# A change to a kernel

A Trainium2 kernel in raw Bass. Each change is traced through the code before it is run; then its result is given, and at the end why.

## The inputs

From the reference program:

~~~python
D_MODEL = 1024
BATCH = 1
SEQ = 512
DEPTH = 2
D_ATTN = 512
ATTN_HEADS = 4
ATTN_QK_DIM = 64
ATTN_V_DIM = 128
Q_BLOCK = 128
REL_BUCKETS = 32
REL_MAX_DISTANCE = 128
SUBLN_EPS = 1e-5
D_HYENA = 512
HYENA_ORDER = 2
HYENA_SHORT_CONV = 3
N_DIRS = 2
FILTER_BANDS = 16
FILTER_EMB = 2 * FILTER_BANDS + 1
FILTER_WIDTH = 64
FAST_DECAY_PCT = 0.3
SLOW_DECAY_PCT = 1.5
DECAY_TARGET = 1e-2
NORM_EPS = 1e-6
FILTER_CH = N_DIRS * HYENA_ORDER * D_HYENA
W_IN_COLS = 4 * D_ATTN + 4 * D_HYENA + 2 * D_MODEL
GDN_HEADS = 4
GDN_DK = 128
GDN_DV = 128
GDN_CHUNK = 64
CONV_K = 4
MLA_HEADS = 8
MLA_Q_LORA = 384
MLA_KV_LORA = 256
MLA_NOPE = 128
MLA_ROPE = 64
MLA_DV = 128
ROPE_THETA = 10000.0
LRU_WIDTH = 512
LRU_BLOCKS = 8
LRU_BW = LRU_WIDTH // LRU_BLOCKS
RG_C = 8.0
RMS_EPS = 1e-6
L2_EPS = 1e-6
GDN_WIDTH = GDN_HEADS * GDN_DV
MLA_WIDTH = MLA_HEADS * MLA_DV
MIX_WIDTH = GDN_WIDTH + MLA_WIDTH + LRU_WIDTH
MLA_QK = MLA_NOPE + MLA_ROPE
IN_WIDTH = sum(IN_SPLITS)
def setup_inputs(seed=0):
    out = dict(first_inputs(seed))
    for name, value in second_inputs(seed + 1).items():
        if name != "x":
            out[name + "_2"] = value
    return out
def setup_inputs(seed=0):
    import zlib
    import numpy as np
    out = dict(_drawn_inputs(seed))
    spreads = {}
    factors = {'conv_b': 6.359,
     'flt_b1': 3.507,
     'flt_b2': 2.712,
     'flt_freq': 8.0,
     'norm_gain_2': 8.0,
     'gdn_out_norm_2': 8.0,
     'mla_q_norm_2': 8.0,
     'mla_kv_norm_2': 8.0,
     'lru_conv_b_2': 4.9,
     'lru_b_r_2': 27.911,
     'lru_b_i_2': 8.0,
     'final_norm_2': 26.775}
    for name, (base, spread) in spreads.items():
        noise = np.random.default_rng([zlib.crc32(name.encode()), seed]).standard_normal(out[name].shape)
        drawn = base * np.exp(spread * noise) if base else spread * noise
        out[name] = __import__('jax').numpy.asarray(drawn.astype(out[name].dtype))
    for name, factor in factors.items():
        out[name] = (out[name] * factor).astype(out[name].dtype)
    return out
~~~

## The kernel

This version passes the check below. Parts that the changes do not touch are left out, as marked.

~~~python
import math
from contextlib import ExitStack
import numpy as np
import concourse.bass as bass
from concourse import mybir
ALU = mybir.AluOpType
ACT = mybir.ActivationFunctionType
AX = mybir.AxisListType
F32 = mybir.dt.float32
F32R = mybir.dt.float32r
P = 128
S = 512
D = 1024
KT = D // P
NT = S // P
DEPTH = 2
NCONST = 4
H = 4
# ... lines 19 to 28 left out
CH = 64
# ... lines 30 to 38 left out
LEVELS = [1, 2, 4, 8, 16, 32]
# ... lines 40 to 60 left out
CON, NCON = columns([("ident", P), ("incl", P), ("lvl", len(LEVELS) * CH), ("incl64", CH), ("id64", CH), ("neg", P), ("cos", S), ("sin", S),
# ... lines 62 to 79 left out
TURN_AT = {1: "vN", 2: "kN"}
# ... lines 81 to 84 left out
def psum_plan():
# ... lines 86 to 116 left out
    for l in range(DEPTH):
# ... lines 118 to 127 left out
        for n in range(1, len(LEVELS)):
            jobs += [("P", l, n, tt) for tt in range(NT)] + ([("qr", l, n - 3)] if n >= 3 else [])
            jobs += [(TURN_AT[n], l, tt) for tt in range(NT)] if n in TURN_AT else []
            jobs += [(g, l, n, tt) for tt in range(NT) for g in (("dXT", "dX") if n < len(LEVELS) - 1 else ("dXT",))]
        jobs += [("qr", l, 3)] + [job for pr in range(NT // 2) for job in (("w", l, pr, 0), ("w", l, pr, 1), ("u_", l, 2 * pr), ("u_", l, 2 * pr + 1))]
# ... lines 133 to 148 left out
    per = {"pa": 2, "ph": 2}
    for job in psum_plan():
        g, l, n = job[0], job[1], job[-1]
        if g == "wo2":
            split += [("wo2a", l, m) for m in {0: (0, 1), 1: ()}.get(n, (n,))]
        if g in SPLIT or g in PAIRED and n % 2 == 0:
            split.append(job)
        if g in per and n % per[g] == 0:
            direct.append((job, (g, l, n + per[g] - 1)))
    return split, direct
def load_order():
    at = {job: n for n, job in enumerate(psum_plan())}
    split, direct = weight_chunks()
    at.update({("wo2a", l, j): at["wo2", l, 0 if j == 1 else j] - (0.03 if j == 1 else 0.05) for l in range(DEPTH) for j in range(KT)})
    todo = [(-9, "layer", 0), (-7, "transforms", 0), (-6, "bias rows", 0)]
    todo += [(at[split[n - 4]] + 0.1 if n >= 4 else -10 if n < 2 else -8, "split", n) for n in range(len(split))]
    for n in range(len(direct)):
        todo.append((-5 if n < 2 else at[direct[n - 2][1]] + 0.2, "direct", n))
    for l in range(DEPTH):
        todo += [(at["flt", l, 0, 3, 1] + 0.3, "filter weights", l), (at["u", l, 9] + 0.3, "park", l),
                 (at["iy", l, 0, 3] + 0.3, "unpark", l),
                 (at["iy", l, 1, 3] + 0.3, "bias", l), (at["os", l, H - 1] + 0.3, "x in", f"A{l}"),
                 (at["ps", l] + 0.3, "x out", f"A{l}"), (at["mo", l, MH - 1] + 0.4, "x in", f"B{l}")]
        if l:
            todo += [(at["os", l - 1, H - 1] + 0.4, "layer", l), (at["wo2", l - 1, KT - 1] + 0.3, "x out", f"B{l - 1}")]
    todo += [(at["ps", DEPTH - 1] + 0.2, "gate blocks", 0), (at["mo", 0, MH - 1] + 0.3, "gate blocks", 1)]
    return [what for _, *what in sorted(todo)]
NORMS = {"A0": 0, "A1": 1, "B0": 2, "B1": 3, "F": 4}
LV = len(LEVELS)
STEPS = {
    "post_acc": (DEPTH, KT - 1), "wo_x": (DEPTH, KT), "post_root": (DEPTH,), "post_inv": (DEPTH,), "norm_sum": (DEPTH,),
    "norm_root": (5,), "norm_inv": (5,), "gains": (), "sq_acc": (DEPTH,), "ones": (), "sel": (), "gc_rows": (DEPTH,), "g_sig": (DEPTH,), "g_col": (DEPTH,), "row_hi": (DEPTH, 2), "l2_rows": (DEPTH,), "g_raw": (DEPTH,), "relb": (H,), "onehot": (), "sq": (3, KT), "h": (5, KT), "h_hi": (8, KT), "h_lo": (4, KT // 2), "h_lo_odd": (4, KT // 2), "h_rest": (4, KT),
    "post": (DEPTH, KT), "x": (DEPTH, KT // 2), "x_odd": (DEPTH, KT // 2),
    "lam_sums": (DEPTH, 2), "lam_exp": (DEPTH,), "uc_mid": (DEPTH, 12),
    "lmax": (DEPTH, H, NT, 2), "exp": (DEPTH, H, NT, 2), "w": (DEPTH, H, NT), "o_sq": (DEPTH, H), "ya": (DEPTH, H),
    "mlp_arg": (DEPTH, 3), "mlp_sb": (DEPTH, 3), "decay": (DEPTH, ORDERS, 4), "pq1": (DEPTH, ORDERS, 4),
# ... lines 185 to 191 stand in the diff
    "XT0": (DEPTH, NT), "Mt": (DEPTH, NT), "Mt_next": (DEPTH, LV - 2, NT), "state0": (DEPTH,), "on_sq": (DEPTH, H),
    "cq_sq": (DEPTH, 5), "cq_norm": (DEPTH, 3), "ckv_norm": (DEPTH, 2), "cq_hi": (DEPTH, 3), "cq_lo": (DEPTH, 3), "ckv_hi": (DEPTH, 2), "ckv_lo": (DEPTH, 2), "qr_rot": (DEPTH, 4), "qr_sb": (DEPTH, 4),
    "oc_hi": (DEPTH, 4), "oc_rest": (DEPTH, 4), "oa_hi": (DEPTH, 4), "oa_rest": (DEPTH, 4), "wo2_half": (DEPTH, KT),
    "kr_hi": (DEPTH,), "kr_lo": (DEPTH,), "qr_hi": (DEPTH, MH), "qr_lo": (DEPTH, MH), "mmax": (DEPTH, MH, NT), "mp": (DEPTH, MH, NT), "mixed": (DEPTH, 12),
}
def program(nc, t):
    ctx = ExitStack()
    with ctx:
        def sb(name, shape):
            return ctx.enter_context(nc.sbuf_tensor(name, shape, F32))
        def sem(name):
            return ctx.enter_context(nc.semaphore(name))
        h_hi = sb("h_hi", [P, KT, S])
        h_lo = sb("h_lo", [P, KT, S])
        wraw = sb("wraw", [P, 2, CHUNK])
        w_hi = sb("w_hi", [P, 2, CHUNK])
        w_lo = sb("w_lo", [P, 2, CHUNK])
        wdir = sb("wdir", [P, 2, CHUNK])
        con = sb("con", [P, NCON])
        colA = sb("colA", [P, DEPTH, NCOL_A])
        colB = sb("colB", [P, DEPTH, NCOL_B])
        ones = sb("ones", [P, P])
        rs = sb("rs", [P, S])
        tmp = sb("tmp", [P, 2, S])
        small = sb("small", [P, 64])
        cols = sb("cols", [P, 40])
        lamv = sb("lamv", [P, 4, 64])
        mlpw = sb("mlpw", [FW, 2 * FW + DIRS * FW])
        mlpc = sb("mlpc", [DIRS * FW, 4])
        heads = sb("heads", [P, DEPTH, 2, H])
        sel = sb("sel", [P, SEL])
        relb = sb("relb", [2 * BUCKETS, H])
        banks = [ctx.enter_context(nc.psum_tensor(f"bank{i}", [P, 512], F32)) for i in range(8)]
        ARENA = 31424
        with nc.sbuf_tensor("arena", [P, ARENA], F32) as arena:
            pass
# ... lines 228 to 276 left out
        rb = region([("oa", 2048), ("oc", 2048), ("mq", 1536), ("mkv", 1024), ("kr", 512), ("v", 2048), ("lt", 2048),
                     ("kbe", 2048), ("XT", 2048), ("X", 2048), ("q", 2048), ("k", 2048), ("qg", 2048), ("at", 2048),
                     ("Pm", 2048), ("Mt", 2048), ("spare", 1536), ("gN", 64), ("egl", H * NC_), ("gP", 64)])
# ... lines 280 to 286 left out
        X, XT = view(rb, "X", 4, H, CH), view(rb, "XT", 4, H, CH)
        Pm, Mt = view(rb, "Pm", 4, H, CH), view(rb, "Mt", 4, H, CH)
        kbe, kg, vb = view(rb, "kbe", 4, H, P), view(rb, "k", 4, H, P), view(rb, "q", 4, H, P)
        wT, uB = view(rb, "Pm", 4, 2, H, CH), view(rb, "Mt", 4, H, P)
        st = view(rb, "X", 2, H, P)
        vnew = arena[:, rb["X"] + 1024:rb["X"] + 2048].rearrange("p (b g c) -> p b g c", b=4, g=2)
# ... lines 293 to 295 left out
        graw = arena[0:GATES, rb["kbe"]:rb["kbe"] + S]
        g_x, g_y, g_s, g_s2, g_acc, g_neg, g_rest, g_exp = (
            arena[:, rb["kbe"] + S + 16 * n:rb["kbe"] + S + 16 * n + 16] for n in range(8))
        g_scale = arena[:, rb["kbe"] + S + 128:rb["kbe"] + S + 128 + H]
        g_wide = arena[:, rb["kbe"] + S + 160:rb["kbe"] + S + 160 + NT * QUAD].rearrange("p (t m) -> p t m", t=NT)
        l2row = rs[:, :]
        qr = view(rb, "v", 4, S)
        qn, kn = view({"qn": rb["lt"]}, "qn", MH, S), view({"kn": rb["XT"]}, "kn", MH, S)
# ... lines 304 to 309 left out
        lu, lr, li, la, lbb = (view(rb, n, 4, S) for n in ("lt", "XT", "X", "qg", "at"))
# ... lines 311 to 321 left out
        oa_hi = typed("oa_hi", rb["X"], 4 * S).rearrange("p (h s) -> p h s", h=4)
# ... lines 323 to 334 left out
        gP = view(rb, "gP", 64)
        gpair = gP.rearrange("p (t r n) -> p t r n", t=NT, r=4)
        kpair, vpair = ([arena[:, at:at + 1024].rearrange("p (k h i) -> p k h i", k=NC_, h=2) for at in ats]
                        for ats in ((rb["XT"] + 1024, rb["X"] + 1024), (rb["oa"], rb["oa"] + 1024)))
# ... lines 339 to 344 left out
        def bh(a, n=H):
            return a.unsqueeze(1).broadcast_to([P, n, CH])
# ... lines 347 to 394 left out
        def up(name, *index):
            raised[name] += 1
            assert raised[name] == count(name, *index), (name, index)
            return steps[name]
        def after(name, *index):
            return steps[name], count(name, *index)
        def bank(*job):
            return banks[PLACE[job][0]]
        def filled(*job):
            return bank_full[PLACE[job][0]]
        def full(*job):
            return bank_full[PLACE[job][0]], PLACE[job][1]
        def release(*job):
            return bank_read[PLACE[job][0]]
        def read(*job):
            return bank_read[PLACE[job][0]], PLACE[job][1]
# ... lines 411 to 491 left out
        def _(pe):
# ... lines 493 to 550 left out
            def token_sums(job, tiles):
                ps = take(*job)
                for n, (src, other, at, waits) in enumerate(tiles):
                    for wait in waits:
                        pe.wait_ge(*after(*wait))
                    wide_ = other.shape[-1]
                    for tt in range(NT):
                        ins = mm(ps[:, 4 * tt + at:4 * tt + at + wide_], src[:, tt * P:(tt + 1) * P], other,
                                 start=n == 0 and tt == 0, stop=n == len(tiles) - 1 and tt == NT - 1)
                ins.then_inc(filled(*job), 1)
            def spread(job, col, *wait):
                ps = take(*job)
                pe.wait_ge(*after(*wait))
                for tt in range(NT):
                    ins = mm(ps[:, tt * P:(tt + 1) * P], col[:, tt:tt + 1].broadcast_to([P, P]), ident, start=True, stop=True)
# ... lines 566 to 738 left out
            for l in range(DEPTH):
# ... lines 740 to 767 left out
                def broadcast(ps, group, n, which):
                    count_ = (4, 4 * H)[n]
                    quad = slice(QUAD * group, QUAD * group + count_)
                    return mm(ps[:, 0:S], sel[quad, which:which + 1].bitcast(F32R).broadcast_to([count_, P]),
# ... lines 772 to 881 left out
                for tt in range(NT):
                    ps = take("X0", l, tt)
                    pe.wait_ge(*after("XT0", l, tt))
                    for h in range(H):
                        for c in halves:
                            ins = mm(ps[c, h * CH:(h + 1) * CH], XT[c, tt, h, :], id64[c, :], start=True, stop=True)
                    ins.then_inc(filled("X0", l, tt), 1)
                for n in range(1, len(LEVELS)):
                    for tt in range(NT):
                        ps = take("P", l, n, tt)
                        pe.wait_ge(*(after("Mt", l, tt) if n == 1 else after("Mt_next", l, n - 2, tt)))
                        pe.wait_ge(*(read("dX", l, n - 1, tt) if n > 1 else read("X0", l, tt)))
                        for h in range(H):
                            for c in halves:
                                ins = mm(ps[c, h * CH:(h + 1) * CH], Mt[c, tt, h, :], X[c, tt, h, :], start=True, stop=True)
                        ins.then_inc(filled("P", l, n, tt), 1)
                    if n >= 3:
                        tile("qr", n - 3)
                    if n in TURN_AT:
                        natural(TURN_AT[n], {"kN": kpair, "vN": vpair}[TURN_AT[n]])
                    for tt in range(NT):
                        pe.wait_ge(*read("P", l, n, tt))
                        pe.wait_ge(*(read("dXT", l, n - 1, tt) if n > 1 else after("XT0", l, tt)))
                        ps = take("dXT", l, n, tt)
                        for h in range(H):
                            for c in halves:
                                ins = mm(ps[c, h * CH:(h + 1) * CH], Pm[c, tt, h, :], XT[c, tt, h, :], start=True, stop=True)
                        ins.then_inc(filled("dXT", l, n, tt), 1)
                        if n < len(LEVELS) - 1:
                            ps = take("dX", l, n, tt)
                            for h in range(H):
                                for c in halves:
                                    ins = mm(ps[c, h * CH:(h + 1) * CH], XT[c, tt, h, :], Pm[c, tt, h, :],
                                             start=True, stop=True)
                            ins.then_inc(filled("dX", l, n, tt), 1)
                tile("qr", 3)
# ... lines 918 to 930 stand in the diff
                        ps = take("u_", l, tt)
                        for h in range(H):
                            for c in halves:
                                ins = mm(ps[c, h * P:(h + 1) * P], XT[c, tt, h, :], vb[c, tt, h, :], start=True, stop=True)
                        ins.then_inc(filled("u_", l, tt), 1)
                pe.wait_ge(*read("u_", l, NT - 1))
                pe.wait_ge(*after("qg", l, H - 1))
                pe.wait_ge(*read("qk", l, NT - 1))
                for ck in range(NC_):
                    tt, off = ck // 2, CH * (ck % 2)
                    c = ck % 2
                    pairs = [(g, p, part) for g in range(2) for p, part in enumerate(halves)]
                    pe.wait_ge(*(read("su", l, ck - 1, 1) if ck else after("state0", l)))
                    ps = take("vn", l, ck)
                    for g, p, part in pairs:
                        ins = mm(ps[part, g * P:(g + 1) * P], wT[:, tt, p, 2 * c + g, :], st[:, ck % 2, 2 * g + p, :],
                                 start=True, stop=True)
                    ins.then_inc(filled("vn", l, ck), 1)
                    tile("qn", ck)
                    out = [take("oc", l, ck, p) for p in range(2)]
                    for g, p, part in pairs:
                        mm(out[p][:, g * CH:(g + 1) * CH], st[:, ck % 2, 2 * g + p, :], qg[:, 2 * g + p, ck * CH:(ck + 1) * CH],
                           start=g == 0, stop=False)
                    pe.wait_ge(*read("vn", l, ck))
                    if ck < NC_ - 1:
                        new = [take("su", l, ck, p) for p in range(2)]
                        for g, p, part in pairs:
                            ins = mm(new[p][:, g * P:(g + 1) * P], kg[part, tt, 2 * c + g, :], vnew[part, ck % 4, g, :],
                                     start=True, stop=True)
                            if g == 1:
                                ins.then_inc(filled("su", l, ck, p), 1)
                    for g, p, part in pairs:
                        ins = mm(out[p][:, g * CH:(g + 1) * CH], vnew[part, ck % 4, g, :], dtm[part, tt, 2 * c + g, :],
                                 start=False, stop=g == 1)
                        if g == 1:
                            ins.then_inc(filled("oc", l, ck, p), 1)
# ... lines 967 to 1051 left out
        def _(act):
            a = nc.scalar.activation
            steps_done = [0]
            def link(ins):
                steps_done[0] += 1
                ins.then_inc(act_step, 1)
                act.wait_ge(act_step, steps_done[0])
            act.dma_start(onehot_raw, t["onehot"]).then_inc(bias_in, 16)
            act.dma_start(relb[:, :], t["rel_bias"]).then_inc(bias_in, 16)
            def split_weights(n):
                act.wait_ge(raw_in[n % 2], 16 * (n // 2 + 1))
                f = chunk_size(split[n])
                a(w_hi[:, n % 2, 0:f].bitcast(F32R), wraw[:, n % 2, 0:f], ACT.Copy).then_inc(hi_done, 1)
# ... lines 1065 to 1079 left out
            def parts_hi(ph, src, wait):
                for k in range(KT):
# ... lines 1082 to 1084 left out
                    a(h_hi[:, k, :].bitcast(F32R), src[:, k, :], ACT.Copy).then_inc(up("h_hi", PARTS[ph], k), 1)
# ... lines 1086 to 1110 left out
            def keep_bias(which):
                for n in which:
                    h, half = n // 2, n % 2
                    act.wait_ge(*full("bias", h, half))
                    a(wide[:, h, half * 512:half * 512 + 512], bank("bias", h, half)[:, :], ACT.Copy).then_inc(release("bias", h, half), 1)
            keep_bias(range(4))
            for l in range(DEPTH):
# ... lines 1118 to 1120 left out
                if l == 0:
                    keep_bias(range(4, 2 * H))
                    act.wait_ge(const_in, 16 * NCONST)
                    a(sel[:, :].bitcast(F32R), con[:, CON["sel"]:CON["sel"] + SEL], ACT.Copy).then_inc(up("sel"), 1)
                def keep(g, j):
                    dst = {"q": qA, "k": kA, "v": vA, "gh": PH, "ga": PA}[g]
                    await_split(g, l, j)
                    a(dst[:, j, :], bank(g, l, j)[:, 0:S], ACT.Copy, scale=0.125 if g == "q" else 1.0).then_inc(release(g, l, j), 1)
# ... lines 1129 to 1146 left out
                def filter_twos(turn):
                    if turn:
                        act.wait_ge(*after("hg", l, 0))
                    for part in range(2):
                        act.wait_ge(*full("fs", l, turn, 2 * part + 1))
                        a(tmp[:, part, :], bank("fs", l, turn, 2 * part + 1)[:, :], ACT.Copy).then_inc(release("fs", l, turn, 2 * part + 1), 1)
# ... lines 1153 to 1174 left out
                def signal_twos(o):
                    act.wait_ge(*after("hg", l, 1))
                    for n, (part, r) in enumerate(US_SUMS):
                        if r >= 2:
                            act.wait_ge(*full("us", l, o, n))
                            a(u23[:, part, r - 2, :], bank("us", l, o, n)[:, :], ACT.Copy).then_inc(release("us", l, o, n), 1)
# ... lines 1181 to 1198 left out
                for o in range(ORDERS):
                    if o == 0:
                        act.wait_ge(*after("pq1", l, 1, 3))
                    for tb in range(4):
                        act.wait_ge(*full("ut", l, o, tb))
                        a(uN[:, tb, :], bank("ut", l, o, tb)[:, :], ACT.Copy).then_inc(release("ut", l, o, tb), 1)
# ... lines 1205 to 1215 left out
                for h in range(H):
                    act.wait_ge(*full("vt", l, h))
                    a(vA[:, h, :], bank("vt", l, h)[:, 0:S], ACT.Copy).then_inc(release("vt", l, h), 1)
# ... lines 1219 to 1229 left out
                def keep_w(h, i):
# ... lines 1231 to 1233 left out
                    a(WT[:, h % 2, :, i * P:(i + 1) * P],
                               bank("wt", l, h, i)[:, :].rearrange("p (k q) -> p k q", k=NT), ACT.Copy).then_inc(release("wt", l, h, i), 1)
                    act.wait_ge(*read("wt", l, h, i))
                def keep_values(h):
                    act.wait_ge(*full("o", l, h))
                    a(oA[:, h, :], bank("o", l, h)[:, 0:S], ACT.Copy).then_inc(release("o", l, h), 1)
# ... lines 1240 to 1273 left out
                for j in range(KT):
# ... lines 1275 to 1285 left out
                    a(PH[:, j, :], bank("wo", l, j)[:, 0:S], ACT.Copy, scale=ca("post", j)).then_inc(release("wo", l, j), 1)
# ... lines 1287 to 1293 left out
            for l in range(DEPTH):
# ... lines 1295 to 1300 left out
                def keep(job, dst):
                    await_split(*job)
                    a(dst, bank(*job)[:, 0:S], ACT.Copy).then_inc(release(*job), 1)
                    act.wait_ge(*read(*job))
                def keep_values_tile(j):
                    await_split("vv", l, j)
                    a(vn[:, j - j % 2:j - j % 2 + 2, 2 * P * (j % 2):2 * P * (j % 2 + 1)].rearrange("p h (t d) -> p t h d", t=2),
                      bank("vv", l, j)[:, 0:S].rearrange("p (t h d) -> p t h d", t=2, h=2), ACT.Copy).then_inc(release("vv", l, j), 1)
# ... lines 1309 to 1316 left out
                def swap_halves(src, dst, *names):
                    for n in range(4):
                        m = n ^ 1
                        ins = a(dst[32 * n:32 * n + 32, :], src[32 * m:32 * m + 32, 0:S], ACT.Copy)
# ... lines 1321 to 1347 left out
                for half in range(2):
                    a(kr[ROPE * half:ROPE * half + ROPE, :], bank("gba", l)[ROPE:P, 0:S], ACT.Copy)
                a(graw, bank("gba", l)[0:GATES, 0:S], ACT.Copy).then_inc(release("gba", l), 1)
# ... lines 1351 to 1359 left out
                act.wait_ge(*after("ga_dt", l))
                link(a(g_y, g_x, ACT.Abs))
                link(a(g_y, g_y, ACT.Exp, scale=-1.0))
                a(g_scale, heads[:, l, 0, :], ACT.Exp).then_inc(up("ga_y", l), 1)
                for j in range(4):
                    act.wait_ge(*after("lv", l, j))
                    a(lbb[:, j, :], lbb[:, j, :], ACT.Sqrt).then_inc(up("lsq", l, j), 1)
                def silu_z(j):
                    if j >= 2:
                        act.wait_ge(*after("lz_used", l, j - 2))
# ... lines 1370 to 1385 left out
                for p in range(2):
                    for c in range(2):
                        ins = a(gpair[halves[p], :, 1, 2 * c:2 * c + 2], gcol4[halves[c], :, 1, p:H:2], ACT.Copy)
                ins.then_inc(up("gc_pair", l), 1)
                silu_z(3)
                act.wait_ge(*full("gR", l))
                a(rows[:, 1, :].bitcast(F32R), bank("gR", l)[:, 0:S], ACT.Copy).then_inc(up("row_hi", l, 0), 1)
                act.wait_ge(*full("l2", l))
                a(l2row, bank("l2", l)[:, 0:S], ACT.Sqrt, bias=EPS6).then_inc(release("l2", l), 1)
                act.wait_ge(*read("l2", l))
                act.sem_inc(up("l2_root", l), 1)
                act.wait_ge(*after("decays", l))
                link(a(th(g_exp), gcol4[:, :, 1, :], ACT.Exp))
                a(gcol4[:, :, 3, :], th(g_rest), ACT.Exp).then_inc(up("exp_gc", l), 1)
                for h in range(H):
                    act.wait_ge(*full("gB", l, h, 1))
                    a(qg[:, h, :], bank("gB", l, h, 1)[:, 0:S], ACT.Exp).then_inc(up("egb", l, h), 1)
                act.wait_ge(*after("l2_inv", l))
                a(rows[:, 0, :].bitcast(F32R), l2row, ACT.Copy).then_inc(up("row_hi", l, 1), 1)
                keep(("mq", l, 0), cq[:, 0, :])
                keep(("mq", l, 1), cq[:, 1, :])
                for tt in range(NT):
                    act.wait_ge(*after("dclip", l, tt))
                    a(dtm[:, tt, :, :], dtm[:, tt, :, :], ACT.Exp).then_inc(up("dexp", l, tt), 1)
                keep(("mq", l, 2), cq[:, 2, :])
                keep(("mkv", l, 0), ckv[:, 0, :])
                keep(("mkv", l, 1), ckv[:, 1, :])
                for j in range(5):
                    dst, src = (cqs[:, j, :], cq[:, j, :]) if j < 3 else (l2sq[:, j - 3, :], ckv[:, j - 3, :])
                    a(dst, src, ACT.Square).then_inc(up("cq_sq", l, j), 1)
                root(("qs", l), QL, EPS6)
                root(("ks", l), KVL, EPS6, tmp[:, 1, :])
                for tt in range(NT):
                    act.wait_ge(*full("X0", l, tt))
                    a(X[:, tt, :, :], bank("X0", l, tt)[:, 0:H * CH].rearrange("p (h i) -> p h i", h=H), ACT.Copy).then_inc(release("X0", l, tt), 1)
                    act.wait_ge(*read("X0", l, tt))
                def turn_queries(h):
                    act.wait_ge(*((after("kr", l), after("ckv_norm", l, 1))[h] if h < 2 else after("qr_sb", l, h - 2)))
                    swap_halves(qr[:, h, :], tmp[:, h % 2, :], "qr_rot", l, h)
                for n in range(1, len(LEVELS)):
                    for tt in range(NT):
                        act.wait_ge(*full("P", l, n, tt))
                        if n > 1:
                            act.wait_ge(*full("dX", l, n - 1, tt))
# ... lines 1430 to 1435 stand in the diff
                        for j in range(3):
                            act.wait_ge(*after("cq_norm", l, j))
                            a(cq_hi[:, j, :].bitcast(F32R), cq[:, j, :], ACT.Copy).then_inc(up("cq_hi", l, j), 1)
                    if n >= 3:
                        keep(("qr", l, n - 3), qr[:, n - 3, :])
                    if n == 4:
                        for j in range(2):
                            act.wait_ge(*after("ckv_norm", l, j))
                            a(ckv_hi[:, j, :].bitcast(F32R), ckv[:, j, :], ACT.Copy).then_inc(up("ckv_hi", l, j), 1)
                keep(("qr", l, 3), qr[:, 3, :])
                for pr in range(NT // 2):
                    for c, part in enumerate(halves):
                        act.wait_ge(*full("w", l, pr, c))
                        a(wT[:, 2 * pr:2 * pr + 2, c, :, :],
                          bank("w", l, pr, c)[:, :].rearrange("p (t n i) -> p t n i", t=2, i=CH), ACT.Copy).then_inc(release("w", l, pr, c), 1)
                        act.wait_ge(*read("w", l, pr, c))
                    for tt in (2 * pr, 2 * pr + 1):
                        act.wait_ge(*full("u_", l, tt))
                        a(uB[:, tt, :, :], bank("u_", l, tt)[:, :].rearrange("p (h i) -> p h i", h=H), ACT.Copy).then_inc(release("u_", l, tt), 1)
                        act.wait_ge(*read("u_", l, tt))
                for ck in range(NC_):
                    keep(("qn", l, ck), qn[:, ck, :])
                    for p in range(2):
                        act.wait_ge(*full("oc", l, ck, p))
                        a(oa[:, p:H:2, ck * CH:(ck + 1) * CH],
                          bank("oc", l, ck, p)[:, 0:P].rearrange("p (g i) -> p g i", g=2), ACT.Copy).then_inc(release("oc", l, ck, p), 1)
                        act.wait_ge(*read("oc", l, ck, p))
                    for g, j in BESIDE_STATE[ck]:
                        if g == "vv":
                            keep_values_tile(j)
                        else:
                            keep((g, l, j), kn[:, j, :])
                    if ck in ROTATED_AT:
                        turn_queries(ROTATED_AT.index(ck))
                for h in range(H):
                    a(onsq[:, h, :], oa[:, h, :], ACT.Square).then_inc(up("on_sq", l, h), 1)
                def turned_hi(h):
                    own = slice(ROPE * (h % 2), ROPE * (h % 2) + ROPE)
                    a(qr_parts[own, h, :].bitcast(F32R), qr[own, h // 2, :], ACT.Copy).then_inc(up("qr_hi", l, h), 1)
                act.wait_ge(*full("qn", l, MH - 1))
                act.wait_ge(*after("kr", l))
                a(kr_parts[:, 0, :].bitcast(F32R), kr, ACT.Copy).then_inc(up("kr_hi", l), 1)
# ... lines 1478 to 1497 left out
                def mkeep(h, i):
# ... lines 1499 to 1501 left out
                    a(PT[:, h % 2, 0:i + 1, i * P:(i + 1) * P],
                               bank("mt", l, h, i)[:, 0:(i + 1) * P].rearrange("p (k q) -> p k q", k=i + 1), ACT.Copy).then_inc(release("mt", l, h, i), 1)
                    act.wait_ge(*read("mt", l, h, i))
                def keep_values(h):
                    act.wait_ge(*full("mo", l, h))
                    a(ob[:, h, :], bank("mo", l, h)[:, 0:S], ACT.Copy).then_inc(release("mo", l, h), 1)
# ... lines 1508 to 1510 left out
                for n, (h, i) in enumerate(todo):
# ... lines 1512 to 1518 left out
                    if 8 <= n < 12:
                        act.wait_ge(*after("qr_lo", l, MH - 1))
                        a(oc_hi[:, n - 8, :].bitcast(F32R), oc[:, n - 8, :], ACT.Copy).then_inc(up("oc_hi", l, n - 8), 1)
# ... lines 1522 to 1525 left out
                for h in range(4):
                    act.wait_ge(*after("mixed", l, h))
                    a(oa_hi[:, h, :].bitcast(F32R), oa[:, h, :], ACT.Copy).then_inc(up("oa_hi", l, h), 1)
# ... lines 1529 to 1535 left out
        def _(dve):
            v = nc.vector
            steps_done = [0]
            def link(ins):
                steps_done[0] += 1
                ins.then_inc(dve_step, 1)
                dve.wait_ge(dve_step, steps_done[0])
# ... lines 1543 to 1814 left out
                v.scalar_tensor_tensor(e_col, part[:, :, 2], 2.0, e_col, ALU.mult, ALU.add).then_inc(release("ps", l), 1)
# ... lines 1816 to 1853 left out
            for l in range(DEPTH):
# ... lines 1855 to 1908 left out
                v.tensor_tensor(th(g_x), raw, heads[:, l, 1, :].unsqueeze(1).broadcast_to([P, NT, H]),
                                ALU.add).then_inc(release("gT", l), 1)
                dve.wait_ge(*read("gT", l))
                v.sem_inc(up("ga_dt", l), 1)
                conv(10)
                conv(11)
                dve.wait_ge(*after("ga_y", l))
# ... lines 1916 to 1918 left out
                v.scalar_tensor_tensor(th(g_acc), th(g_acc), -1.0, g_scale.unsqueeze(1).broadcast_to([P, NT, H]), ALU.mult,
                                       ALU.mult).then_inc(up("g_col", l), 1)
                def chunk_totals():
# ... lines 1922 to 1926 left out
                    v.tensor_copy(g_wide.rearrange("p t (q n) -> p t q n", n=2 * H),
                                  gN.rearrange("p (t r) -> p t r", t=NT)[:, :, 0:2 * H].unsqueeze(2).broadcast_to([P, NT, H, 2 * H])).then_inc(up("decays", l), 1)
                for j in range(4):
                    dve.wait_ge(*after("lsq", l, j))
# ... lines 1931 to 1933 left out
                    v.tensor_tensor_scan(oc[:, j, :], la[:, j, :], lbb[:, j, :], 0.0, ALU.mult, ALU.add).then_inc(up("lh", l, j), 1)
                    dve.wait_ge(*after("lh", l, j))
# ... lines 1936 to 1940 left out
                for j in range(2):
                    dve.wait_ge(*read("lz", l, j))
                    v.tensor_tensor(oc[:, j, :], oc[:, j, :], tmp[:, j % 2, :], ALU.mult).then_inc(up("lz_used", l, j), 1)
                for j in range(2, 4):
                    dve.wait_ge(*read("lz", l, j))
                    v.tensor_tensor(oc[:, j, :], oc[:, j, :], tmp[:, j % 2, :], ALU.mult).then_inc(up("lz_used", l, j), 1)
# ... lines 1947 to 1951 left out
                v.reciprocal(l2row, l2row).then_inc(up("l2_inv", l), 1)
                dve.wait_ge(*after("row_hi", l, 1))
                less_hi(0, l2row).then_inc(up("l2_rows", l), 1)
                dve.wait_ge(*after("exp_gc", l))
                v.tensor_tensor(gcol4[:, :, 2, :], th(g_exp), gcol4[:, :, 0, :], ALU.mult).then_inc(up("beta_decay", l), 1)
                for h in range(H):
                    dve.wait_ge(*after("egb", l, h))
                    if h == 0:
                        dve.wait_ge(*after("gc_pair", l))
                    part, g = halves[h % 2], h // 2
                    v.tensor_tensor(dtm[part, :, g:H:2, :], by_chunk(bank("gB", l, h, 1)[part, 0:S]),
                                    gpair[part, :, 1, g:H:2].unsqueeze(3).broadcast_to([CH, NT, 2, CH]),
                                    ALU.subtract).then_inc(release("gB", l, h, 1), 1)
                    dve.wait_ge(*read("gB", l, h, 1))
                for tt in range(NT):
                    v.tensor_scalar(dtm[:, tt, :, :], dtm[:, tt, :, :], 0.0, None, ALU.min).then_inc(up("dclip", l, tt), 1)
                for j in range(8):
                    dve.wait_ge(*full("lb", l, j))
                    if j < 4:
                        v.scalar_tensor_tensor(qB[:, j, :], qB[:, j, :], P ** -0.5, bank("lb", l, j)[:, 0:S],
                                               ALU.mult, ALU.mult).then_inc(release("lb", l, j), 1)
                    else:
                        v.scalar_tensor_tensor(pair_of(kpair, j - 4), in_chunks(gqkv(j)), 1.0, in_chunks(bank("lb", l, j)[:, 0:S]),
                                               ALU.mult, ALU.mult).then_inc(release("lb", l, j), 1)
                dve.wait_ge(*read("lb", l, 7))
                for tt in range(NT):
                    dve.wait_ge(*after("dexp", l, tt))
                    link(v.tensor_tensor(dtm[:, tt, :, :], dtm[:, tt, :, :], bh(incl64), ALU.mult))
                for h in range(H):
                    dve.wait_ge(*full("gB", l, h, 0))
                    part, g = halves[h % 2], h // 2
                    v.tensor_tensor(ltm[part, :, g:H:2, :], dtm[part, :, g:H:2, :],
                                    by_chunk(bank("gB", l, h, 0)[part, 0:S]), ALU.mult).then_inc(release("gB", l, h, 0), 1)
                    dve.wait_ge(*read("gB", l, h, 0))
                for h in range(H):
                    dve.wait_ge(*after("egb", l, h))
# ... lines 1988 to 2013 stand in the diff
                    dve.wait_ge(*read("kk", l, tt))
                    link(v.tensor_tensor(Mt[:, tt, :, :], ltm[:, tt, :, :], bh(lvl(0)), ALU.mult))
                    v.tensor_tensor(XT[:, tt, :, :], bh(id64), Mt[:, tt, :, :], ALU.subtract).then_inc(up("XT0", l, tt), 1)
                    dve.wait_ge(*after("XT0", l, tt))
                own_causal(0)
                own_causal(1)
                second_level(0)
                own_causal(2)
                second_level(1)
                own_causal(3)
                second_level(2)
                second_level(3)
                dve.wait_ge(*read("qk", l, NT - 1))
                for p in range(2):
                    for c in range(2):
                        ins = v.tensor_copy(gpair[halves[p], :, :, 2 * c:2 * c + 2], gcol4[halves[c], :, :, p:H:2])
                link(ins)
                def rotate_keys():
                    dve.wait_ge(*after("kr_rot", l))
                    link(v.tensor_tensor(kr[:, :], kr[:, :], cosT, ALU.mult))
                    link(v.tensor_tensor(tmp[:, 0, :], tmp[:, 0, :], sinT, ALU.mult))
                    v.tensor_tensor(kr[:, :], kr[:, :], tmp[:, 0, :], ALU.add).then_inc(up("kr", l), 1)
                    dve.wait_ge(*after("kr", l))
                def rotate(h):
                    dve.wait_ge(*after("qr_rot", l, h))
                    link(v.tensor_tensor(tmp[:, h % 2, :], tmp[:, h % 2, :], sinT, ALU.mult))
# ... lines 2040 to 2047 stand in the diff
                        if not last:
                            dve.wait_ge(*full("dX", l, n, tt))
                        v.tensor_tensor(XT[:, tt, :, :], XT[:, tt, :, :], bank("dXT", l, n, tt)[:, 0:H * CH].rearrange("p (h i) -> p h i", h=H), ALU.subtract).then_inc(release("dXT", l, n, tt), 1)
                        dve.wait_ge(*read("dXT", l, n, tt))
# ... lines 2052 to 2057 stand in the diff
                        for j in range(3):
                            v.scalar_tensor_tensor(cq[:, j, :], cq[:, j, :], cb("qn", j), rs[:, :], ALU.mult, ALU.mult).then_inc(up("cq_norm", l, j), 1)
                            dve.wait_ge(*after("cq_norm", l, j))
                    if n == 2:
                        for j in range(3):
                            dve.wait_ge(*after("cq_hi", l, j))
                            v.tensor_tensor(cq_lo[:, j, :].bitcast(F32R), cq[:, j, :], cq_hi[:, j, :],
                                            ALU.subtract).then_inc(up("cq_lo", l, j), 1)
                    if n == 4:
                        for j in range(2):
                            dve.wait_ge(*after("ckv_hi", l, j))
                            v.tensor_tensor(ckv_lo[:, j, :].bitcast(F32R), ckv[:, j, :], ckv_hi[:, j, :],
                                            ALU.subtract).then_inc(up("ckv_lo", l, j), 1)
                        rotate_keys()
                    if n == 3:
                        dve.wait_ge(*read("ks", l))
                        link(v.reciprocal(tmp[:, 1, :], tmp[:, 1, :]))
                        for j in range(2):
# ... lines 2076 to 2081 stand in the diff
                for ck in range(NC_):
                    tt, off = ck // 2, CH * (ck % 2)
                    c = ck % 2
                    dve.wait_ge(*full("vn", l, ck))
                    if ck >= 4:
                        dve.wait_ge(*full("oc", l, ck - 4, 1))
                    v.tensor_tensor(vnew[:, ck % 4, :, :], uB[:, tt, 2 * c:2 * c + 2, :], bank("vn", l, ck)[:, 0:2 * P].rearrange("p (g i) -> p g i", g=2), ALU.subtract).then_inc(release("vn", l, ck), 1)
                    dve.wait_ge(*read("vn", l, ck))
                    if ck < NC_ - 1:
                        if ck:
                            dve.wait_ge(*full("oc", l, ck - 1, 1))
                        for h in range(H):
                            if h < 2:
                                dve.wait_ge(*full("su", l, ck, h))
                            ins = v.scalar_tensor_tensor(st[:, (ck + 1) % 2, h, :], st[:, ck % 2, h, :],
                                                            egl[:, h, ck:ck + 1],
                                                            bank("su", l, ck, h % 2)[:, (h // 2) * P:(h // 2 + 1) * P], ALU.mult, ALU.add)
                            if h >= 2:
                                ins.then_inc(release("su", l, ck, h - 2), 1)
                                dve.wait_ge(*read("su", l, ck, h - 2))
                            else:
                                link(ins)
                    if ck - 1 in ROTATED_AT:
                        rotate(ROTATED_AT.index(ck - 1))
                def turned_lo(h):
                    own = slice(ROPE * (h % 2), ROPE * (h % 2) + ROPE)
                    other = slice(ROPE * (1 - h % 2), ROPE * (1 - h % 2) + ROPE)
                    dve.wait_ge(*after("qr_hi", l, h))
                    v.tensor_tensor(qr_parts[other, h, :].bitcast(F32R), qr[own, h // 2, :], qr_parts[own, h, :],
                                    ALU.subtract).then_inc(up("qr_lo", l, h), 1)
                dve.wait_ge(*after("kr_hi", l))
                link(v.memset(kr_parts[:, 1:3, :], 0.0))
                link(v.tensor_tensor(kr_parts[0:ROPE, 1, :].bitcast(F32R), kr[0:ROPE, :], kr_parts[0:ROPE, 0, :], ALU.subtract))
                v.tensor_tensor(kr_parts[ROPE:P, 2, :].bitcast(F32R), kr[ROPE:P, :], kr_parts[ROPE:P, 0, :],
                                ALU.subtract).then_inc(up("kr_lo", l), 1)
                for h in range(6):
# ... lines 2118 to 2128 left out
                def mlogits(h, i):
# ... lines 2130 to 2132 left out
                    link(v.tensor_reduce(small[:, 17:18], ps[:, 0:(i + 1) * P], AX.X, ALU.max))
# ... lines 2134 to 2184 left out
        def _(pool):
# ... lines 2186 to 2189 left out
            def next_blocks(l):
                for n in range(1, len(LEVELS) - 1):
# ... lines 2192 to 2242 left out
        for part, m in enumerate((np.cos(th), -np.sin(th))):
# ... lines 2244 to 2247 left out
def constants(t):
# ... lines 2249 to 2253 left out
    for n, s in enumerate(LEVELS):
# ... lines 2255 to 2298 left out
    whole.update(pa=x["w_pa"], ph=x["w_ph"], wo=x["w_out"], qn=uq[..., :P].reshape(DEPTH, QL, -1),
                 qr=uq[..., P:].reshape(DEPTH, QL, -1), kn=ukv[..., :P].reshape(DEPTH, KVL, -1),
                 vv=ukv[..., P:].reshape(DEPTH, KVL, -1))
# ... lines 2302 to 2351 left out
~~~

## The check

Each version is built for the chip and then run in the instruction-level simulator with its race detector on. The run must end, and the outputs must be finite and agree with the reference within bounds. A version can fail by a data race, a semaphore race, a deadlock, NaN or inf, wrong values, a read of memory that it has not written, or a refusal by the build. The simulator fills memory that was never written with NaN and refuses most reads of bytes that still belong to an earlier tile. The race detector takes semaphore waits and drains, with what follows from them, as order. Queue order serves between TensorE's matmuls and transposes, except in the row-tile case below; on another engine it does not order a compute instruction's write after an earlier compute instruction's read, whatever the distance. It also counts as data races, when nothing orders them, two engines on one PSUM bank and 32-partition quadrant, reads included; two matmuls from different row tiles of one tiling mode into one bank and quadrant; and two Pool instructions in which different Q7 cores both read or both write the same 16 partitions, the cores being counted from each operand's start partition. A wait on an engine's compute instruction covers its earlier compute instructions. Most reads of SBUF or PSUM bytes last written under another tensor's name are refused, padding included.

## Change 1, to the kernel above

~~~diff
--- before.py
+++ after.py
@@ -185,7 +185,7 @@
     "hg": (DEPTH, ORDERS), "yeo": (DEPTH, ORDERS, 4), "z_out": (DEPTH, ORDERS, 4), "zh_used": (DEPTH, 4),
     "ga_sig": (DEPTH, 2), "gh_sig": (DEPTH, 2), "gated": (DEPTH, KT), "post_sq": (DEPTH, KT),
     "lx_mid": (DEPTH, 4), "lru_y": (DEPTH,), "loga": (DEPTH, 4), "la": (DEPTH, 4), "lt": (DEPTH, 4), "lv": (DEPTH, 4),
-    "lsq": (DEPTH, 4), "lh": (DEPTH, 4), "gc_pair": (DEPTH,), "ga_dt": (DEPTH,), "ga_y": (DEPTH,), "lz_used": (DEPTH, 4),
+    "lsq": (DEPTH, 4), "lh": (DEPTH, 4), "gc_pair": (DEPTH,), "keys_kept": (DEPTH, NT), "xt_scaled": (DEPTH, NT), "ga_dt": (DEPTH,), "ga_y": (DEPTH,), "lz_used": (DEPTH, 4),
     "l2_root": (DEPTH,), "l2_inv": (DEPTH,), "on_inv": (DEPTH,), "z_silu": (DEPTH, 3), "kr_rot": (DEPTH,), "kr": (DEPTH,), "gc_mid": (DEPTH, 12),
     "gc_sb": (DEPTH, 12), "decays": (DEPTH,), "l2_sq": (DEPTH, 8), "exp_gc": (DEPTH,),
     "beta_decay": (DEPTH,), "egb": (DEPTH, H), "dclip": (DEPTH, NT), "dexp": (DEPTH, NT), "qg": (DEPTH, H),
@@ -918,13 +918,13 @@
                 pe.wait_ge(*read("kN", l, NT - 1))
                 pe.wait_ge(*read("vN", l, NT - 1))
                 for pr in range(NT // 2):
-                    pe.wait_ge(*read("dXT", l, len(LEVELS) - 1, 2 * pr + 1))
+                    pe.wait_ge(*after("xt_scaled", l, 2 * pr + 1))
                     out = [take("w", l, pr, c) for c in range(2)]
                     for tt in (2 * pr, 2 * pr + 1):
                         for h in range(H):
                             at_ = (H * (tt % 2) + h) * CH
                             for c, part in enumerate(halves):
-                                ins = mm(out[c][:, at_:at_ + CH], kbe[part, tt, h, :], XT[part, tt, h, :], start=True, stop=True)
+                                ins = mm(out[c][:, at_:at_ + CH], kbe[part, tt, h, :], X[part, tt, h, :], start=True, stop=True)
                                 if tt % 2 and h == H - 1:
                                     ins.then_inc(filled("w", l, pr, c), 1)
                     for tt in (2 * pr, 2 * pr + 1):
@@ -1430,6 +1430,14 @@
                         a(Pm[:, tt, :, :], bank("P", l, n, tt)[:, 0:H * CH].rearrange("p (h i) -> p h i", h=H),
                                    ACT.Copy).then_inc(release("P", l, n, tt), 1)
                         act.wait_ge(*read("P", l, n, tt))
+                    if n == 1:
+                        for tt in range(NT):
+                            act.wait_ge(*full("vN", l, tt))
+                            a(vb[:, tt, :, :], bank("vN", l, tt)[:, :].rearrange("p (h i) -> p h i", h=H), ACT.Copy).then_inc(release("vN", l, tt), 1)
+                    if n == 2:
+                        for tt in range(NT):
+                            act.wait_ge(*full("kN", l, tt))
+                            a(kbe[:, tt, :, :], bank("kN", l, tt)[:, :].rearrange("p (h i) -> p h i", h=H), ACT.Copy).then_inc(up("keys_kept", l, tt), 1)
                     if n == 4:
                         swap_halves(kr, tmp[:, 0, :], "kr_rot", l)
                     if n == 2:
@@ -1988,26 +1996,21 @@
                     link(v.tensor_copy(egl[:, h, :], qg[:, h, CH - 1:S:CH]))
                     v.tensor_tensor(qg[:, h, :], qg[:, h, :], qB[:, h, :], ALU.mult).then_inc(up("qg", l, h), 1)
                     dve.wait_ge(*after("qg", l, h))
-                def gcols(tt, r):
+                def gcols(tt, r, wide_=P):
                     n = (tt * 4 + r) * 4
-                    return gP[:, n:n + H].unsqueeze(2).broadcast_to([P, H, P])
+                    return gP[:, n:n + H].unsqueeze(2).broadcast_to([P, H, wide_])
                 def own_causal(tt):
                     dve.wait_ge(*full("qk", l, tt))
                     v.tensor_tensor(dtm[:, tt, :, :], dtm[:, tt, :, :], bank("qk", l, tt)[:, 0:H * CH].rearrange("p (h i) -> p h i", h=H), ALU.mult).then_inc(release("qk", l, tt), 1)
                 def second_level(tt):
                     v.tensor_tensor(Mt[:, tt, :, :], ltm[:, tt, :, :], bh(lvl(1)), ALU.mult).then_inc(up("Mt", l, tt), 1)
-                def keys_in_rows():
-                    dve.wait_ge(*full("kN", l, NT - 1))
-                    for tt in range(NT):
-                        dve.wait_ge(*full("kN", l, tt))
-                        ps = bank("kN", l, tt)[:, :].rearrange("p (h i) -> p h i", h=H)
-                        v.tensor_tensor(kbe[:, tt, :, :], ps, gcols(tt, 2), ALU.mult)
-                        v.tensor_tensor(kg[:, tt, :, :], ps, gcols(tt, 3), ALU.mult).then_inc(release("kN", l, tt), 1)
-                def values_in_rows():
-                    for tt in range(NT):
-                        dve.wait_ge(*full("vN", l, tt))
-                        ps = bank("vN", l, tt)[:, :].rearrange("p (h i) -> p h i", h=H)
-                        v.tensor_tensor(vb[:, tt, :, :], ps, gcols(tt, 0), ALU.mult).then_inc(release("vN", l, tt), 1)
+                def keys_in_rows(tt):
+                    dve.wait_ge(*after("keys_kept", l, tt))
+                    ps = bank("kN", l, tt)[:, :].rearrange("p (h i) -> p h i", h=H)
+                    v.tensor_tensor(kg[:, tt, :, :], ps, gcols(tt, 3), ALU.mult).then_inc(release("kN", l, tt), 1)
+                def scale_inverse(tt):
+                    link(v.tensor_tensor(X[:, tt, :, :], XT[:, tt, :, :], gcols(tt, 2, CH), ALU.mult))
+                    v.tensor_tensor(XT[:, tt, :, :], XT[:, tt, :, :], gcols(tt, 0, CH), ALU.mult).then_inc(up("xt_scaled", l, tt), 1)
                 for tt in range(NT):
                     dve.wait_ge(*full("kk", l, tt))
                     v.tensor_tensor(ltm[:, tt, :, :], ltm[:, tt, :, :], bank("kk", l, tt)[:, 0:H * CH].rearrange("p (h i) -> p h i", h=H), ALU.mult).then_inc(release("kk", l, tt), 1)
@@ -2040,8 +2043,6 @@
                     link(v.tensor_tensor(qr[:, h, :], qr[:, h, :], cosT, ALU.mult))
                     v.tensor_tensor(qr[:, h, :], qr[:, h, :], tmp[:, h % 2, :], ALU.add).then_inc(up("qr_sb", l, h), 1)
                 for n in range(1, len(LEVELS)):
-                    if n in TURN_AT:
-                        {"vN": values_in_rows, "kN": keys_in_rows}[TURN_AT[n]]()
                     for tt in range(NT):
                         last = n == len(LEVELS) - 1
                         dve.wait_ge(*full("dXT", l, n, tt))
@@ -2052,6 +2053,11 @@
                         if not last:
                             v.tensor_tensor(X[:, tt, :, :], X[:, tt, :, :], bank("dX", l, n, tt)[:, 0:H * CH].rearrange("p (h i) -> p h i", h=H), ALU.subtract).then_inc(release("dX", l, n, tt), 1)
                             dve.wait_ge(*read("dX", l, n, tt))
+                        else:
+                            scale_inverse(tt)
+                        if n == 2 and tt < NT // 2:
+                            keys_in_rows(2 * tt)
+                            keys_in_rows(2 * tt + 1)
                     if n == 1:
                         dve.wait_ge(*read("qs", l))
                         recip()
@@ -2076,6 +2082,7 @@
                             v.scalar_tensor_tensor(ckv[:, j, :], ckv[:, j, :], cb("kvn", j), tmp[:, 1, :], ALU.mult,
                                                             ALU.mult).then_inc(up("ckv_norm", l, j), 1)
                             dve.wait_ge(*after("ckv_norm", l, j))
+                dve.wait_ge(*full("u_", l, NT - 1))
                 v.memset(st[:, 0, :, :], 0.0).then_inc(up("state0", l), 1)
                 dve.wait_ge(*after("state0", l))
                 dve.wait_ge(*read("u_", l, NT - 1))
~~~

### Trace

1. The hunks, in order.
 - STEPS gains `keys_kept` and `xt_scaled`, each (DEPTH, NT).
 - PE: the "w" product waits on `xt_scaled` and streams X instead of XT.
 - ACT: at n == 1 it copies the vN banks raw into `vb` and releases them. At n == 2 it copies the kN banks raw into `kbe` and raises `keys_kept`.
 - DVE helpers: `gcols` gains a width, `keys_in_rows(tt)` writes only `kg`, `values_in_rows` goes, and `scale_inverse(tt)` writes X, then XT.
 - DVE loop: the turn call at the head of each level goes. `scale_inverse` runs at n = 5. Two `keys_in_rows` run after tt = 0 and tt = 1 of n = 2.
 - DVE: the state memset waits for full("u_", l, 3).

2. Is the algebra the same? The old w was the sum over partition j of (K[j,d]·g2[j])·XT[j,i]. The new one is K[j,d]·(XT[j,i]·g2[j]). The old u was the sum of XT[j,i]·(V[j,d]·g0[j]), and the new one moves g0[j] onto XT. Both factors are per partition and per head slot, so they can move across the contraction. Slot layout: `dtm[part, :, g:H:2, :]` puts head parity in the partition half and chunk/pair in the slot. `gpair[halves[p], :, :, 2*c:2*c+2]` fills gP the same way, and XT, built from Mt and ltm, shares that layout. Rows 0 and 2 of gP are the rows used before. The values agree up to rounding.

3. Order inside `scale_inverse`. The XT subtraction at n = 5 is followed by `dve.wait_ge(*read("dXT", ...))`, so its write has landed. The X product is wrapped in `link`, so it is complete before XT is scaled in place. X thus takes unscaled XT times g2, as required. Shapes are [P, 4, 64] on all operands, all SBUF and all starting at partition 0, so the rule on inputs in different quadrants is not touched.

4. Does PE still read X when DVE overwrites it at n = 5? PE's last reads of X are the P(5, tt) products, all four issued before any dXT(5, tt). DVE holds full("dXT", l, 5, tt) first, and matmuls complete in program order, as the Trainium skill's TensorE page says. P(5) is therefore finished. XT[tt] is read by dXT(5, tt) itself, and that is the awaited job. There is no dX at n = 5. X[tt] was last written by DVE at n = 4, followed by a wait on its own release.

5. Does w see finished operands? For pr = 0 PE waits on xt_scaled(l, 1), which covers tt = 0, 1; for pr = 1 it waits on (l, 3). The increment sits on the XT multiply, after the linked X multiply. `vb`: PE waits read("vN", l, 3), now raised by ACT's fourth copy, which covers the first three. `kbe`: PE waits read("kN", l, 3), raised by DVE after it waited keys_kept(l, 3). That chain reaches ACT's kbe copies.

6. X shares bytes with `st`: view(rb, "X", 2, H, P) is 1024 columns, exactly X's 4·4·64. Could the memset of st[:, 0] hit tiles 0 and 1 while w reads them? The added `dve.wait_ge(*full("u_", l, NT - 1))` comes first, and PE issues both pairs' w before u_(3). `vnew` starts at X+1024, beyond X. The same columns 1024 to 2047 held half of kpair, last read by kN at n = 2.

7. What did `vb` (region "q") hold when ACT now writes it? It held qB. The qg products that read qB precede `up("Mt", l, tt)` on DVE, each followed by a wait, and PE waits Mt before P(1), hence before vN. PE's qk reads come earlier on PE too. Full vN carries all of this to ACT.

8. Region "kbe" held graw, the g_* scratch and g_wide. ACT's last printed read there is Exp of g_rest, raising exp_gc. DVE waits for that, Mt follows on DVE, PE waits Mt, and ACT waits full kN. DVE reads g_exp before the same Mt. g_wide's consumers among the left-out matmuls are not shown; those ahead of kN on PE are covered. Later, ACT writes qn[:, 4..7] over kbe only after full("qn", ...), behind every w product.

9. The removed wait is full("kN", l, 3) ahead of kg[0]. The printed call passes `kpair` to `natural`; kpair lies in XT+1024 and X+1024, while kg lies in "k". An early kg[0] write does not touch kN's source. The body of `natural` is left out.

10. PSUM sharing. ACT reads bank kN(tt), then `keys_kept` rises, then DVE reads it, so the two engines are never on it together. Are the four kN jobs in distinct banks? The old code required all four full before releasing any, so they must be. vN is read by ACT alone. Each release still happens once per job, and each `take` of a reused bank is chained through it, so changing the incrementing engine leaves the counts unchanged.

11. Could the later kN release deadlock? PE at n = 2 fills P(0..3), kN(0..3), then dXT/dX(2, 0), and so on. DVE releases kN 0 and 1 only after dXT and dX of tile 0. Taking plan order round eight banks: P takes b0..b3, kN b4..b7, dXT/dX(0) b0, b1, dXT/dX(1) b2, b3, which ACT released. dXT(2, 2) takes b4 and dX(2, 2) b5, released after tile 0; tile 3 takes b6, b7, released after tile 1. With six banks in rotation, kN would take b4, b5, b0, b1, tile 0 b2, b3, tile 1 b4, b5, and tile 2 b0, b1: also free in time. The lines that set PLACE are left out.

12. Engine cycle at n = 1: ACT finishes all P(1) copies, then waits for vN, which PE issues right after P(1). PE's dXT(1) needs XT0 and ACT's P and vN releases. At n = 2 ACT's kN copies need P(2, 3), which needs dX(1, 3) released by DVE; DVE does that before n = 2. DVE's keys_kept(0) and (1) need nothing later from DVE. Memset: u_(3) needs xt_scaled, already raised, plus ACT's P and qr copies. No cycle appears.

13. Does `up` stay in sequence? keys_kept and xt_scaled rise for tt = 0..3 in order, per layer, each on one engine. Some 115 printed step names plus 16 bank semaphores and a few dozen others leave two more below the 256 on the core, of which some are reserved. The ACT copies read fp32 PSUM and write SBUF, which is legal.

14. The riskiest new access is X as scaled inverse under the `st` memset, closed by the added full("u_") wait. The next is the delayed kN release, which fits plausible rotations though PLACE is unseen. No fault emerges from the printed lines; the forecast is a pass.

Verdict before the run: it passes the check (chance of passing: 86 in 100).

### Result

The version passed the check. It also gave the right result on a Trainium2 chip.

## Why change 1 passed

A near version failed with a data race:

~~~text
RaceCondition: Single-core race (core 0)
WRITE(arena) without proper synchronization with prior op READ(arena) which is PE instruction #4794, but this WRITE is only synchronized with PE instructions through #4784.
Prior Instruction I-6723 :  PE Matmult wait:S[bank_read7]>=68 out=[dt.float32@bank6_set:[[512, 128], [1, 64]]] in=[dt.float32@arena_set+15360:[[31424, 64], [1, 64]], dt.float32@arena_set+11264:[[31424, 64], [1, 128]]] start_tensor_calc=True stop_tensor_calc=True tile_size=(64, 128) tile_position=(0, 0) 
Current Instruction I-17808 : DVE Memset out=[dt.float32@arena_set+15360:[[31424, 128], [1, 512]]] mode=Const constant=0  update:S[state0]++1
~~~

From that version to this one:

~~~diff
--- before.py
+++ after.py
@@ -2083,4 +2083,5 @@
                                                             ALU.mult).then_inc(up("ckv_norm", l, j), 1)
                             dve.wait_ge(*after("ckv_norm", l, j))
+                dve.wait_ge(*full("u_", l, NT - 1))
                 v.memset(st[:, 0, :, :], 0.0).then_inc(up("state0", l), 1)
                 dve.wait_ge(*after("state0", l))
~~~

The change makes the last X a scaled inverse that PE reads in the "w" product: `mm(out[c][:, at_:at_ + CH], kbe[part, tt, h, :], X[part, tt, h, :], ...)`. `st = view(rb, "X", 2, H, P)` lies on the same bytes, and DVE clears its first 512 columns, which are X tiles 0 and 1 (256 columns each).

The near version lacked only `dve.wait_ge(*full("u_", l, NT - 1))`. Its message names the pair: PE Matmult I-6723, reading `arena_set+15360` and `arena_set+11264` on 64 partitions, against DVE Memset I-17808, writing 512 columns from `arena_set+15360`. By the `rb` sizes, kbe and X lie 4096 columns apart, as 11264 and 15360 do. DVE was ordered only through PE instruction #4784, and the reader is #4794.

In the kernel before the change, "w" read XT. The last X readers were the P(5) products, and DVE's wait on the full dXT(5) bank covered those. With the added line, DVE waits for the last u_ job. PE issues both pairs of "w" before it, and the check's rule that a wait on an engine's compute instruction covers its earlier compute instructions orders every X read before the memset. The Trainium skill's TensorE page agrees that matmuls complete in program order.

The trace in hindsight. The forecast was right. Step 6 decided it: the memset of `st[:, 0]` against the "w" reads of X, closed by the added wait. The near version's message confirms exactly that pair.

Step 13 has a false count: "Some 115 printed step names". The printed STEPS hold 104 names with the two new ones, 102 before. No semaphore shortage follows, and the build accepted the kernel.

Step 11 rested on assumed bank rotations, since the lines that set PLACE are left out. The pass settles that the later kN release causes no deadlock. Steps 8 and 9 left g_wide's readers and the body of `natural` open. The simulator reported no race there, and the chip run gave the right result.

To carry over. When a change makes a matmul read a buffer whose bytes a later write reuses under another name, check that the later write waits for that new reader and not only for the buffer's former last reader.
